# A change to a kernel

A Trainium2 kernel in Tile. Each change is traced through the code before it is run; then its result is given, and at the end why.

## The inputs

From the reference program:

~~~python
D_MODEL = 1024
BATCH = 1
SEQ = 1024
DEPTH = 1
H_R = 8
N_R = 64
C_R = H_R * N_R
DECAY_LORA = 64
AAA_LORA = 64
GATE_LORA = 128
RW_SIZES = (C_R, C_R, C_R, DECAY_LORA, AAA_LORA, GATE_LORA)
RW_COLS = sum(RW_SIZES)
LNX_EPS = 64e-5
H_M = 4
DK_M = 64
DV_M = 128
C_MQK = H_M * DK_M
C_MV = H_M * DV_M
ML_SIZES = (C_MQK, C_MQK, C_MV, C_MV, H_M, H_M)
ML_COLS = sum(ML_SIZES)
QK_CONV = 4
CHUNK = 64
GATE_CAP = 15.0
N_IN = RW_COLS + ML_COLS
D_MIX = C_R + C_MV
D_FF = 2816
FFN_CONV = 3
NORM_EPS = 1e-6
_first_inputs = first_inputs
_narrow_inputs = first_inputs
DEPTH_2 = 2
HEAD_DIM = 64
A_HEADS = 4
B_HEADS = 6
C_Q_HEADS = 6
C_KV_HEADS = 2
C_GROUP = C_Q_HEADS // C_KV_HEADS
A_W = A_HEADS * HEAD_DIM
B_W = B_HEADS * HEAD_DIM
C_W = C_Q_HEADS * HEAD_DIM
C_KV_W = C_KV_HEADS * HEAD_DIM
Q_BLOCK = 128
BAND_BLOCK = 128
SWA_WINDOW = 128
DILATED_PATTERNS = ((128, 1), (512, 4), (2048, 16))
ROPE_THETA = 10000.0
RMS_EPS = 1e-6
IN_COLS = sum(SPLIT_SIZES)
def setup_inputs(seed=0):
    out = dict(first_inputs(seed))
    for name, value in second_inputs(seed + 1).items():
        if name != "x":
            out[name + "_2"] = value
    return out
def setup_inputs(seed=0):
    import zlib
    import numpy as np
    out = dict(_drawn_inputs(seed))
    spreads = {}
    factors = {'norm_g_2': 6.837, 'b_forget_2': 4.22, 'sinks_2': 8.0}
    for name, (base, spread) in spreads.items():
        noise = np.random.default_rng([zlib.crc32(name.encode()), seed]).standard_normal(out[name].shape)
        drawn = base * np.exp(spread * noise) if base else spread * noise
        out[name] = __import__('jax').numpy.asarray(drawn.astype(out[name].dtype))
    for name, factor in factors.items():
        out[name] = (out[name] * factor).astype(out[name].dtype)
    return out
~~~

## The kernel

This version passes the check below. Parts that the changes do not touch are left out, as marked.

~~~python
import math
from contextlib import ExitStack, contextmanager
import numpy as np
import concourse.bacc as bacc
import concourse.bass as bass
import concourse.tile as tile
from concourse import mybir
from concourse.bass_utils import run_bass_kernel_spmd
F32 = mybir.dt.float32
F32R = mybir.dt.float32r
F16 = mybir.dt.float16
BF16 = mybir.dt.bfloat16
I32 = mybir.dt.int32
AF = mybir.ActivationFunctionType
ALU = mybir.AluOpType
AX = mybir.AxisListType
PSUM = bass.MemoryType.PSUM
DRAM = bass.MemoryType.DRAM
T = 1024
D = 1024
NF = 22
NEG = -1.0e30
NW1 = 27
NW2 = 53
_PC = {}
# ... lines 26 to 32 left out
NP = _n
_CC = {}
# ... lines 35 to 40 left out
NC = _n
def constants():
    c = np.zeros((128, NC), np.float32)
    def put(name, a):
        o, w = _CC[name]
        c[:a.shape[0], o:o + w] = a
# ... lines 47 to 85 left out
class Kern:
    def __init__(self, tc, ap, stop=None, dbg=None):
        self.tc, self.nc, self.ap = tc, tc.nc, ap
        self.n = 0
        self.stop, self.dbg = stop, dbg or {}
    def t(self, pool, shape, tag, dt=F32, **kw):
        self.n += 1
        return pool.tile(shape, dt, tag=tag, name=f"{tag}_{self.n}", **kw)
    @contextmanager
    def pools(self, side=None, **kw):
        with ExitStack() as st:
            out = []
            for name, bufs in kw.items():
                self.n += 1
                if name.startswith("ps"):
                    out.append(st.enter_context(self.tc.tile_pool(name=f"{name}{self.n}", bufs=bufs, space=PSUM, side=side)))
                else:
                    out.append(st.enter_context(self.tc.tile_pool(name=f"{name}{self.n}", bufs=bufs, side=side)))
            yield out if len(out) > 1 else out[0]
    def par(self, name, j=0, n=1):
        o, _ = _PC[name]
        return self.pk[:, o + j:o + j + n]
    def cload(self, pool, name, parts=128):
        o, w = _CC[name]
        t = self.t(pool, [parts, w], "c_" + name)
        self.nc.sync.dma_start(t, self.ap["cst"][:parts, o:o + w])
        return t
    def act(self, out, in_, func=AF.Copy, bias=None, scale=1.0, **kw):
        if bias is None:
            self.nc.scalar.activation(out, in_, func, scale=scale, **kw)
        else:
            self.nc.scalar.activation(out, in_, func, bias=bias, scale=scale, **kw)
    def tt(self, out, a, b, op=ALU.mult, eng=None):
        (eng or self.nc.vector).tensor_tensor(out, a, b, op=op)
    def ts(self, out, a, s1, s2=None, op0=ALU.mult, op1=ALU.add, eng=None):
        if s2 is None:
            (eng or self.nc.vector).tensor_scalar(out, a, s1, None, op0=op0)
        else:
            (eng or self.nc.vector).tensor_scalar(out, a, s1, s2, op0=op0, op1=op1)
    def stt(self, out, a, s, b, op0=ALU.mult, op1=ALU.add, **kw):
        self.nc.vector.scalar_tensor_tensor(out, a, s, b, op0=op0, op1=op1, **kw)
    def mm(self, out, lhsT, rhs, start=True, stop=True):
        self.nc.tensor.matmul(out, lhsT, rhs, start=start, stop=stop)
    def tr(self, out, in_, ident):
        self.nc.tensor.transpose(out, in_, ident)
    def rsqrt(self, pool, v, tag):
        sh = list(v.shape)
        y = self.t(pool, sh, tag + "y")
        q = self.t(pool, sh, tag + "q")
        self.ts(y.bitcast(I32), v.bitcast(I32), 1, op0=ALU.logical_shift_right)
        self.ts(y.bitcast(I32), y.bitcast(I32), -1.0, 1597463007.0)
        for _ in range(4):
            self.tt(q, y, y)
            self.stt(q, q, -0.5, v, op0=ALU.mult, op1=ALU.mult)
            self.stt(y, q, 1.5, y, op0=ALU.add, op1=ALU.mult)
        return y
    def wsplit(self, src, n=1024, lo=None):
        raw = self.t(self.wp, [128, 1024], "wraw")
        self.nc.sync.dma_start(raw[:, :n], src)
        hi = self.t(self.wp, [128, 1024], "whi", F32R)
        lw = self.t(self.wp, [128, 1024], "wlo", F32R)
        for o in range(0, n, 512):
            w = min(512, n - o)
            self.act(hi[:, o:o + w], raw[:, o:o + w])
            self.tt(lw[:, o:o + w], raw[:, o:o + w], hi[:, o:o + w], ALU.subtract, eng=lo)
        return hi, lw
    def mm3(self, acc, w, wsl, x, xsl, first, last):
        wh, wl = w[0][wsl], w[1][wsl]
        xh, xl = x[0][xsl], x[1][xsl]
        self.mm(acc, wh, xh, start=first, stop=False)
        self.mm(acc, wh, xl, start=False, stop=False)
        self.mm(acc, wl, xh, start=False, stop=last)
    def proj(self, ps, src, acts, evac, kt=8, tag="acc", lo=None):
        w = self.wsplit(src, kt * 128, lo=lo)
        for hf in range(2):
            acc = self.t(ps, [128, 512], tag)
            for k in range(kt):
                self.mm3(acc, w, np.s_[:, k * 128:(k + 1) * 128], acts[hf], np.s_[:, k, :],
                         k == 0, k == kt - 1)
            evac(hf, acc)
    def new_act(self, pool):
        return (self.t(pool, [128, 8, 512], "act", F32R), self.t(pool, [128, 8, 512], "act", F32R))
    def split(self, hi, lo, src, scale=None, lo_eng=None):
        if scale is None:
            self.act(hi, src)
            self.tt(lo, src, hi, ALU.subtract, eng=lo_eng)
        else:
            self.act(hi, src, scale=scale)
            self.stt(lo, src, scale, hi, op0=ALU.mult, op1=ALU.subtract)
    def run(self):
        tc, nc, ap = self.tc, self.nc, self.ap
        with self.pools(cst=1) as cp:
            self.cp = cp
            self.pk = self.t(cp, [128, NP], "pk")
            nc.sync.dma_start(self.pk, ap["par"])
            self.ident = self.cload(cp, "ident")
            self.ones = self.t(cp, [128, 4], "ones")
            nc.vector.memset(self.ones, 1.0)
            self.identb = self.t(cp, [128, 128], "identb", BF16)
            nc.vector.tensor_copy(self.identb, self.ident)
            self.dp = tc.tile_pool(name="dram", bufs=1, space=DRAM)
            with self.dp as self.dp:
                self.whole()
    def dram(self, shape, tag):
        self.n += 1
        return self.dp.tile(shape, F32, name=f"{tag}_{self.n}", tag=f"{tag}_{self.n}")
    def whole(self):
        with self.pools(wp=2, psp=3) as (self.wp, self.pp):
            yd = [[self.dram([128, 4, 512], "yd") for _ in range(2)] for _ in range(2)]
            self.block1(yd)
    def block1(self, yd):
        nc, ap = self.nc, self.ap
        gR, gK, gV, gL = (self.dram([128, n, T], "pT") for n in (4, 4, 4, 2))
        gQ, gW, gO = (self.dram([128, 4, T], "pT") for _ in range(3))
        gG = self.dram([128, 1, T], "pT")
        where = ([(gR, j) for j in range(4)] + [(gK, j) for j in range(4)] + [(gV, j) for j in range(4)]
                 + [(gL, 0), (gL, 1)] + [(gQ, j) for j in range(4)] + [(gW, j) for j in range(4)]
                 + [(gO, j) for j in range(4)] + [(gG, 0)])
        RW = [12, 13] + list(range(12))
        ML = [26] + list(range(14, 26))
        right = ExitStack()
        with self.pools(stg=2, bcp=1, a1=2) as (stg, bcp, a1):
            BC = self.t(bcp, [128, 2, 512], "BC")
            acts = [None, self.new_act(a1)]
            def unit(j, halves):
                w = self.wsplit(ap["w_in"][j])
                for hf in halves:
                    acc = self.gemm(w, acts[hf])
                    st = self.t(stg, [128, 512], "stage")
                    self.tt(st, acc, BC[:, hf])
                    g, i = where[j]
                    nc.sync.dma_start(g[:, i, hf * 512:hf * 512 + 512], st)
            with self.pools(a0=2) as a0:
                acts[0] = self.new_act(a0)
                with self.pools(x0=4, nrm=2) as (xp, sp):
                    for hf in range(2):
                        self.first_norm(xp, sp, self.pp, hf, acts[hf], BC)
                for j in RW:
                    unit(j, (0,))
                for j in ML:
                    unit(j, (0, 1))
            names = dict(rc=1, rl=2, re=1, ro=1, r2=2, r3=3, rx=1, psm=2, psc=1, pse=1)
            R = dict(zip(names, right.enter_context(self.pools(side="right", **names))))
            rw = self.rwkv(R, gR, gK, gV, gL, yd[0])
            for _ in range(3):
                next(rw)
            self.mlstm(gQ, gW, gO, gG, yd[1])
            for j in RW:
                unit(j, (1,))
        for _ in rw:
            pass
        if self.stop == "mix":
            for i in range(2):
                for hf in range(2):
                    nc.sync.dma_start(
                        self.dbg["yT"].rearrange("(g k p) t -> p g k t", p=128, k=4)[:, i, :, hf * 512:(hf + 1) * 512],
                        yd[i][hf])
            right.close()
            return
        self.rest(yd, right)
    def first_norm(self, xp, sp, ps, hf, acts, BC):
        nc, ap = self.nc, self.ap
        cs = slice(hf * 512, hf * 512 + 512)
        st = self.stats(1)
        g = self.par("norm1", 0, 8)
        for k in range(8):
            x = self.t(xp, [128, 512], "x")
            nc.sync.dma_start(x, ap["xT"][k * 128:(k + 1) * 128, cs])
            self.act(acts[0][:, k], x, scale=g[:, k:k + 1])
            self.stt(acts[1][:, k], x, g[:, k:k + 1], acts[0][:, k], op0=ALU.mult, op1=ALU.subtract)
            self.stat_add(sp, st, x, [None])
        s = self.stat_sum(ps, "p", st)
        v = self.t(sp, [128, 4], "nv")
        self.ts(v, s[:, 0:4], 1.0 / D, 1e-6)
        bc = self.bcast(ps, "p", self.rsqrt(sp, v, "nr"))
        nc.vector.tensor_copy(BC[:, hf], bc)
    def gemm(self, w, act, tag="p"):
        acc = self.t(self.pp, [128, 512], tag)
        for k in range(8):
            self.mm3(acc, w, np.s_[:, k * 128:(k + 1) * 128], act, np.s_[:, k, :], k == 0, k == 7)
        return acc
    def rest(self, yd, right):
        self.psn = None
        ap = self.ap
        xd = [[self.dram([128, 512], "xd") for _ in range(2)] for _ in range(8)]
        F = [None, None]
        with self.pools(acA=2) as self.acA:
            with self.pools(**self.ffn_pools(0)) as P:
                right.close()
                F[0] = self.half1(0, P, self.acA, yd, xd)
                for _ in range(8):
                    next(F[0])
                rs = ExitStack()
                self.acB = rs.enter_context(self.pools(side="right", acB=2))
                with self.pools(side="right", psn=2) as self.psn, self.pools(side="right", **self.ffn_pools(1)) as P1:
                    F[1] = self.half1(1, P1, self.acB, yd, xd)
                    next(F[1])
                    for a0 in F[0]:
                        pass
                    for a1 in F[1]:
                        pass
            acts = [a0, a1]
            self.psn = None
            if self.stop in ("x1", "ffn"):
                rs.close()
                return
            for l in range(2):
                acts, xd = self.layer2(l, acts, xd)
                if self.stop == f"l{l}":
                    break
            rs.close()
    def ffn_pools(self, hf):
        return dict(fx=1, fg=3, fa=1, nrm=1, ol=3, cr=1)
    def half1(self, hf, P, ac, yd, xd):
        nc, ap = self.nc, self.ap
        fx, fg, fa, sp, ol, cr = P
        ps = self.pp
        cs = slice(hf * 512, hf * 512 + 512)
        xs = self.t(fx, [128, 8, 512], "xs")
        y = self.new_act(ac)
        for i in range(2):
            for j in range(4):
                yl = self.t(ol, [128, 512], "xo")
                nc.sync.dma_start(yl, yd[i][hf][:, j])
                self.split(y[0][:, 4 * i + j], y[1][:, 4 * i + j], yl)
        st = self.stats(1)
        self.out_half(ol, sp, self.pp, "p", xs, y, ap["w_out"],
                      lambda c: ap["xT"][c * 128:(c + 1) * 128, cs], st, [None])
        h2 = self.new_act(ac)
        self.norm_fin(sp, self.psn or ps, "n" if self.psn else "p", st, xs, self.par("norm2", 0, 8), h2)
        if self.stop == "x1":
            self.dump(xs, hf)
            yield
            return
        if hf == 0:
            self.carry = self.t(cr, [128, NF, 2], "carry")
        yield
        gf = self.par("normf", 0, 8)
        st = self.stats(2)
        for gi in range(NF // 2):
            G = []
            for f in (2 * gi, 2 * gi + 1):
                a = self.t(fa, [128, 514], "a")
                if hf == 0:
                    nc.vector.memset(a[:, 0:2], 0.0)
                else:
                    nc.vector.tensor_copy(a[:, 0:2], self.carry[:, f])
                acc = self.gemm(self.wsplit(ap["w_up1"][2 * f]), h2)
                self.act(a[:, 2:514], acc)
                if hf == 0:
                    nc.vector.tensor_copy(self.carry[:, f], a[:, 512:514])
                cv = self.t(fa, [128, 512], "cv")
                self.act(cv, a[:, 0:512], AF.Identity, bias=self.par("fb", f), scale=self.par("fw", f))
                for i in (1, 2):
                    self.stt(cv, a[:, i:i + 512], self.par("fw", 22 * i + f), cv)
                self.act(cv, cv, AF.Silu)
                acc = self.gemm(self.wsplit(ap["w_up1"][2 * f + 1]), h2)
                gh = self.t(fg, [128, 512], "gh", F32R)
                gl = self.t(fg, [128, 512], "gl", F32R)
                self.tt(cv, cv, acc)
                self.split(gh, gl, cv)
                G.append((gh, gl))
            for cq in range(2):
                w = self.wsplit(ap["w_dn"][gi * 2 + cq])
                for ci in range(4):
                    acc = self.t(ps, [128, 512], "p")
                    for j in range(2):
                        o = j * 512 + ci * 128
                        self.mm3(acc, w, np.s_[:, o:o + 128], G[j], np.s_[:, :], j == 0, j == 1)
                    c = cq * 4 + ci
                    self.tt(xs[:, c], xs[:, c], acc, ALU.add)
                    if gi == NF // 2 - 1 and self.stop != "ffn":
                        self.stat_add(sp, st, xs[:, c], [None, gf[:, c:c + 1]])
            yield
        if self.stop == "ffn":
            self.dump(xs, hf)
            yield
            return
        gg = self.t(sp, [128, 8], "gg")
        self.tt(gg, gf, self.par("n2", 0, 8))
        s = self.stat_sum(self.psn, "n", st)
        v = self.t(sp, [128, 8], "nv8")
        self.ts(v[:, 0:4], s[:, 0:4], 1.0 / D, 1e-6)
# ... lines 369 to 375 left out
        acts = self.new_act(ac)
        self.scaled(sp, xs, gg, self.bcast(self.psn, "n", rr), acts)
        bc = self.bcast(self.psn, "n", r)
        for c in range(8):
            self.stt(xs[:, c], xs[:, c], gf[:, c:c + 1], bc, op0=ALU.mult, op1=ALU.mult)
            nc.sync.dma_start(xd[c][hf], xs[:, c])
        yield acts
    def dump(self, xs, hf):
        for c in range(8):
            self.nc.sync.dma_start(self.dbg["xT"][c * 128:(c + 1) * 128, hf * 512:hf * 512 + 512], xs[:, c])
    def stats(self, n):
        return [None] * n
    def stat_add(self, sp, st, x, gains):
        for i, g in enumerate(gains):
            sc = 1.0 if g is None else g
            if st[i] is None:
                st[i] = self.t(sp, [128, 512], f"nacc{i}")
                self.act(st[i], x, AF.Square, scale=sc)
            else:
                sq = self.t(sp, [128, 512], "nsq")
                self.act(sq, x, AF.Square, scale=sc)
                self.tt(st[i], st[i], sq, ALU.add)
    def stat_sum(self, ps, tag, st):
        s = self.t(ps, [128, 512], tag)
        for i, acc in enumerate(st):
            for tb in range(4):
                self.mm(s[:, 4 * i + tb:4 * i + tb + 1], acc[:, tb * 128:(tb + 1) * 128], self.ones[:, 0:1])
        return s
    def bcast(self, ps, tag, r):
        bc = self.t(ps, [128, 512], tag)
        for tb in range(4):
            self.mm(bc[:, tb * 128:(tb + 1) * 128], r[:, tb:tb + 1].to_broadcast([128, 128]), self.ident)
        return bc
    def scaled(self, sp, xs, g, bc, acts):
        for k in range(8):
            h = self.t(sp, [128, 512], "nh", bufs=2)
            self.stt(h, xs[:, k], g[:, k:k + 1], bc, op0=ALU.mult, op1=ALU.mult)
            self.split(acts[0][:, k], acts[1][:, k], h)
    def norm_fin(self, sp, ps, tag, st, xs, g, acts):
        s = self.stat_sum(ps, tag, st)
        v = self.t(sp, [128, 4], "nv")
        self.ts(v, s[:, 0:4], 1.0 / D, 1e-6)
        bc = self.bcast(ps, tag, self.rsqrt(sp, v, "nr"))
        self.scaled(sp, xs, g, bc, acts)
    def out_half(self, ol, sp, ps, tag, xs, y, w, xold, st, gains):
        nc = self.nc
        for c in range(8):
            wt = self.wsplit(w[c])
            xo = self.t(ol, [128, 512], "xo")
            nc.sync.dma_start(xo, xold(c))
            acc = self.t(ps, [128, 512], tag)
            for k in range(8):
                self.mm3(acc, wt, np.s_[:, k * 128:(k + 1) * 128], y, np.s_[:, k, :], k == 0, k == 7)
            self.tt(xs[:, c], xo, acc, ALU.add)
            self.stat_add(sp, st, xs[:, c], gains)
    def rwkv(self, R, gR, gK, gV, gL, yd):
        nc, ap = self.nc, self.ap
# ... lines 433 to 460 left out
        S = self.t(R["r2"], [128, 4, 64], "S")
        nc.vector.memset(S, 0.0)
        self.rk = k
        units = {}
        def elementwise(u):
            units[u] = self.rw_elem(R, u, gR, gK, gV, gL)
        def prepare(u):
            units[u].update(self.rw_prep(R, units[u]))
        elementwise(0)
        prepare(0)
        elementwise(1)
        yield
        for u in range(8):
            S, yps = self.rw_chain(R, units[u], S)
            if u + 1 < 8:
                prepare(u + 1)
            self.rw_out(R, units[u], yps, yd, u)
            if u + 2 < 8:
                elementwise(u + 2)
            del units[u]
            yield
    def rw_elem(self, R, u, gR, gK, gV, gL):
        nc = self.nc
        rl, re, r2, r3, pe_ = R["rl"], R["re"], R["r2"], R["r3"], R["pse"]
        kc = self.rk
        gp = nc.gpsimd
        t0 = 128 * u
        def mix(g, n, j0, M, pool=False):
            raw = self.t(rl, [128, 4, 129], "raw")
            if u == 0:
                nc.vector.memset(raw[:, 0:n, 0:1], 0.0)
                nc.sync.dma_start(raw[:, 0:n, 1:129], g[:, :, 0:128])
            else:
                nc.sync.dma_start(raw[:, 0:n], g[:, :, t0 - 1:t0 + 128])
            if pool:
# ... lines 496 to 503 left out
        L = self.t(re, [128, 2, 128], "ML")
        mix(gL, 2, 12, L)
        tw = self.t(re, [64, 128], "tw")
        self.act(tw, L[0:64, 0], AF.Tanh)
        sg = self.t(r3, [128, 128], "sg")
        self.act(sg, L[:, 1], AF.Tanh, scale=0.5)
        self.ts(sg, sg, 0.5, 0.5)
        CUM = self.t(re, [128, 4, 128], "CUM")
        A = self.t(re, [128, 4, 128], "A")
        uw = self.t(pe_, [128, 4, 128], "e")
        for hp in range(4):
            self.mm(uw[:, hp], kc["wup"][0:64, hp * 128:hp * 128 + 128], tw)
        for hp in range(4):
            self.act(CUM[:, hp], uw[:, hp], AF.Tanh, bias=kc["wa0"][:, hp:hp + 1], scale=0.5)
        ua = self.t(pe_, [128, 4, 128], "e")
        for hp in range(4):
            self.mm(ua[:, hp], kc["wup"][64:128, hp * 128:hp * 128 + 128], L[64:128, 0])
        for hp in range(4):
# ... lines 522 to 529 left out
        E1 = self.t(re, [128, 4, 2, 65], "E1")
        nc.vector.memset(E1[:, :, :, 0:1], 1.0)
        self.act(E1[:, :, :, 1:65], ch(CUM), AF.Exp)
        EN = CUM
        self.act(EN, CUM, AF.Exp, scale=-1.0)
        EC = self.t(r3, [128, 2, 4], "EC")
# ... lines 536 to 538 left out
        KA = self.t(re, [128, 4, 128], "KA")
        SQ = self.t(re, [128, 4, 128], "t1")
        for hp in range(4):
# ... lines 542 to 544 left out
        for hp in range(4):
# ... lines 546 to 552 left out
        for hp in range(4):
            self.mm(bc[:, hp], rnb[:, 2 * hp:2 * hp + 2].rearrange("p a b -> p (a b)"), self.ident)
        self.tt(KA, KA, bc)
        AR = self.t(r2, [128, 4, 2, 128], "AR")
        BK = self.t(re, [128, 4, 4, 64], "BK")
# ... lines 558 to 560 left out
        K2 = self.t(re, [128, 4, 128], "t1")
        for hp in range(4):
            self.ts(K2[:, hp], A[:, hp], 1.0, self.par("k_a", hp), op0=ALU.subtract, op1=ALU.mult)
        self.stt(K2, K2, 1.0, Kx, op0=ALU.add, op1=ALU.mult)
        self.tt(BK[:, :, 0:4:3, :], ch(K2), ch(EN), eng=gp)
        Rx = self.t(re, [128, 4, 128], "MK")
        mix(gR, 4, 0, Rx, pool=True)
        self.tt(AR[:, :, :, 64:128], ch(Rx), E1[:, :, :, 1:65], eng=gp)
        V = self.t(re, [128, 4, 128], "V")
        mix(gV, 4, 8, V, pool=True)
        RK = A
        for hp in range(4):
            self.stt(RK[:, hp], Rx[:, hp], self.par("r_k", hp), K2[:, hp], op0=ALU.mult, op1=ALU.mult)
        bp = self.t(pe_, [128, 4, 128], "e")
        self.mm(fl(bp), kc["bones"], fl(RK))
        BON = self.t(r2, [128, 4, 128], "BON")
        self.tt(BON, bp, V)
        return dict(AR=AR, BK=BK, V=V, BON=BON, EC=EC, sg=sg)
    def rw_prep(self, R, U):
        nc = self.nc
        rx, r2, psm = R["rx"], R["r2"], R["psm"]
        kc = self.rk
        gp = nc.gpsimd
        AR, BK, V = U["AR"], U["BK"], U["V"]
        am = kc["am"]
        H = [slice(0, 64), slice(64, 128)]
        fl2 = lambda x: x.rearrange("p a b -> p (a b)")
        AA = self.t(rx, [128, 8, 2, 64], "AA")
        AM = self.t(r2, [128, 8, 2, 64], "AM")
        for hh in range(2):
            for g in range(2):
                apm = self.t(psm, [128, 4, 128], "m")
                for h2 in range(2):
                    for c in range(2):
                        self.mm(apm[:, h2 * 2 + c], fl2(BK[H[hh], 2 * g + h2, 2 * c:2 * c + 2, :]),
                                AR[H[hh], 2 * g + h2, c, :])
                h0 = hh * 4 + 2 * g
                for T_, o in ((AA, 0), (AM, 64)):
                    self.tt(T_[:, h0:h0 + 2].rearrange("p a c t -> p (a c) t"), apm[:, :, o:o + 64],
                            am[:, None, o:o + 64].to_broadcast([128, 4, 64]))
        GA = self.t(rx, [128, 8, 64], "GA", F16)
        GT = self.t(rx, [128, 8, 64], "GT")
        for c in range(2):
            ur = H[1 - c]
            idb = kc["idc"][ur, None, :].to_broadcast([64, 8, 64])
            self.tt(GA[ur], idb, AA[ur, :, c, :], ALU.add)
            self.tt(GT[ur], idb, AA[ur, :, c, :], ALU.subtract, eng=gp)
        def prod(lhs, rhs):
            p = self.t(psm, [128, 8, 64], "m")
            for h in range(8):
                for ur in H:
                    self.mm(p[ur, h], lhs[ur, h], rhs[ur] if len(rhs.shape) == 2 else rhs[ur, h])
            return p
        bc8 = lambda m: m[:, None, :].to_broadcast([128, 8, 64])
        Y = self.t(rx, [128, 8, 64], "Y16", F16)
        self.tt(Y, prod(GA, kc["id16"]), bc8(kc["lvl"][:, 0]))
        X = self.t(rx, [128, 8, 64], "X16", F16)
        self.tt(X, GA, bc8(kc["lvlx"]), eng=gp)
        UV = self.t(r2, [128, 2, 4, 128], "UV")
        pv = self.t(psm, [128, 4, 128], "m")
        for hp in range(4):
            self.tr(pv[:, hp], V[:, hp], self.ident)
        for c in range(2):
            self.act(UV[H[c], c], pv[H[c]])
        BT = self.t(r2, [128, 2, 4, 128], "BT")
        for c in range(2):
            pb = self.t(psm, [128, 4, 128], "m")
            for hp in range(4):
                self.tr(pb[:, hp], fl2(BK[:, hp, 2 * c:2 * c + 2, :]), self.ident)
            self.act(BT[:, c], pb)
        for li in range(1, 6):
            Z = self.t(rx, [128, 8, 64], "Z16", F16)
# ... lines 633 to 635 left out
            if li < 5:
                Y = self.t(rx, [128, 8, 64], "Y16", F16)
                X = self.t(rx, [128, 8, 64], "X16", F16)
            else:
                Y = self.t(rx, [128, 8, 64], "Yf")
                X = self.t(rx, [128, 8, 64], "Xf")
            self.act(Y, py)
            self.act(X, px)
        AV = self.t(r2, [128, 4, 128], "AV")
        pav = self.t(psm, [128, 4, 128], "m")
        for c in range(2):
            for h in range(8):
                hh, hp = h // 4, h % 4
                self.mm(pav[H[1 - c], hp, hh * 64:hh * 64 + 64], AA[H[c], h, c, :], UV[H[c], c, hp, hh * 64:hh * 64 + 64])
        self.act(AV, pav)
        idb = bc8(kc["idc"])
        Xb = self.t(rx, [128, 8, 64], "Xb", BF16)
        gp.tensor_copy(Xb, X)
        E = self.t(rx, [128, 8, 64], "E", BF16)
        self.tt(E, idb, prod(GT, Y), ALU.subtract)
        self.tt(Y, Y, prod(Xb, E), ALU.add)
        self.tt(X, X, prod(E, Xb), ALU.add)
        E = self.t(rx, [128, 8, 64], "E", BF16)
        self.tt(E, idb, prod(GT, Y), ALU.subtract)
        Xb = self.t(rx, [128, 8, 64], "Xb", BF16)
        self.act(Xb, X)
        TT = self.t(r2, [128, 8, 64], "TT")
        self.tt(TT, X, prod(E, Xb), ALU.add)
        return dict(AM=AM, UV=UV, AV=AV, TT=TT, BT=BT)
    def rw_chain(self, R, U, S):
        nc = self.nc
        rx, r2, psc, psu = R["rx"], R["r2"], R["psc"], R["pse"]
        AR, EC, AM, UV, AV, TT, BT = (U[n] for n in ("AR", "EC", "AM", "UV", "AV", "TT", "BT"))
        H = [slice(0, 64), slice(64, 128)]
        P = self.t(psc, [128, 2, 8, 64], "P")
        for c in range(2):
            ur, yr = H[1 - c], H[c]
            for hp in range(4):
                for hh in range(2):
                    self.mm(P[ur, hh, hp], AR[H[hh], hp, c, 0:64], S[H[hh], hp])
            RH = self.t(rx, [128, 4, 2, 64], "RH")
            self.tt(RH[ur].rearrange("p a h t -> p h a t"), P[ur, :, 0:4],
                    AV[ur].rearrange("p a (h t) -> p h a t", t=64), ALU.add)
            pu = self.t(psu, [128, 4, 128], "e")
            for hp in range(4):
                for hh in range(2):
                    self.mm(pu[ur, hp, hh * 64:hh * 64 + 64], TT[ur, hh * 4 + hp], RH[ur, hp, hh])
            self.act(UV[ur, c], pu[ur])
            psn = self.t(psu, [128, 4, 64], "e")
            for hp in range(4):
                for hh in range(2):
                    self.mm(psn[H[hh], hp], BT[:, c, hp, H[hh]], UV[:, c, hp, H[hh]])
            Sn = self.t(r2, [128, 4, 64], "S")
            self.tt(Sn, S, psn, ALU.add)
            self.tt(Sn, Sn, EC[:, c, :, None].to_broadcast([128, 4, 64]))
            for hp in range(4):
                for hh in range(2):
                    self.mm(P[yr, hh, 4 + hp], AR[H[hh], hp, c, 64:128], S[H[hh], hp], True, False)
                    self.mm(P[yr, hh, 4 + hp], AM[:, hh * 4 + hp, c, :], UV[:, c, hp, H[hh]], False, True)
            S = Sn
        YS = self.t(R["ro"], [128, 8, 64], "YS")
        self.act(YS.rearrange("p (a h) t -> p h a t", h=2), P[:, :, 4:8])
        return S, YS
    def rw_out(self, R, U, YS, yd, u):
        nc = self.nc
        ro, pe_ = R["ro"], R["pse"]
        gp = nc.gpsimd
        mu = self.t(ro, [128, 8], "ymu")
        nc.vector.tensor_reduce(mu, YS, axis=AX.X, op=ALU.add)
        self.ts(mu, mu, 1.0 / 64)
        self.tt(YS, YS, mu[:, :, None].to_broadcast([128, 8, 64]), ALU.subtract, eng=gp)
        YQ = self.t(ro, [128, 8, 64], "YQ")
        self.act(YQ, YS, AF.Square)
        va = self.t(ro, [128, 8], "yva")
        nc.vector.tensor_reduce(va, YQ, axis=AX.X, op=ALU.add)
        self.ts(va, va, 1.0 / 64, 64e-5)
        rs = self.rsqrt(ro, va, "yr")
        self.tt(YS, YS, rs[:, :, None].to_broadcast([128, 8, 64]), eng=gp)
        pyt = self.t(pe_, [128, 4, 128], "e")
        for hp in range(4):
            self.tr(pyt[:, hp], YS[:, 2 * hp:2 * hp + 2].rearrange("p a b -> p (a b)"), self.ident)
        YO = self.t(ro, [128, 4, 128], "YQ")
        for hp in range(4):
            self.act(YO[:, hp], pyt[:, hp], AF.Identity, bias=self.par("lnx_b", hp), scale=self.par("lnx_w", hp))
        self.tt(YO, YO, U["BON"], ALU.add, eng=gp)
        pg = self.t(pe_, [128, 4, 128], "e")
        for hp in range(4):
            self.mm(pg[:, hp], self.rk["wug"][:, hp * 128:(hp + 1) * 128], U["sg"])
        self.tt(YO, YO, pg)
        nc.sync.dma_start(yd[u // 4][:, :, u % 4 * 128:u % 4 * 128 + 128], YO)
    def log1p(self, pool, e, tag):
        sh = list(e.shape)
        d = self.t(pool, sh, tag + "d")
        self.ts(d, e, 2.0, op0=ALU.add)
        self.nc.vector.reciprocal(d, d)
        s = self.t(pool, sh, tag + "s")
        self.tt(s, e, d)
        s2 = self.t(pool, sh, tag + "s2")
        self.tt(s2, s, s)
        p = self.t(pool, sh, tag + "p")
        self.ts(p, s2, 1.0 / 17)
        for k in (15, 13, 11, 9, 7, 5, 3):
            self.stt(p, p, 1.0 / k, s2, op0=ALU.add, op1=ALU.mult)
        self.stt(p, p, 1.0, s, op0=ALU.add, op1=ALU.mult)
        self.ts(p, p, 2.0)
        return p
    def mlstm(self, gQ, gW, gO, gG, yd):
        psm = self.pp
        with self.pools(mc=1) as mc:
            with self.pools(mr=1) as mr:
                G = self.ml_gates(mc, mr, psm, gG)
            with self.pools(mx=1, my=2) as (mx, my):
                self.ml_blocks(mc, mx, my, psm, G, gQ, gW, gO, yd)
    def ml_gates(self, mc, mr, psm, gG):
        nc, ap = self.nc, self.ap
        trikf = self.cload(mr, "trik")
        trik = self.t(mc, [128, 128], "trikb", BF16)
        nc.vector.tensor_copy(trik, trikf)
        sel4 = self.cload(mc, "sel4", 4)
        g0 = self.t(mr, [128, 2, 32], "g0")
        for i in range(2):
            for h in range(4):
                nc.sync.dma_start(g0[h * 32:(h + 1) * 32, i],
                                  gG[4 * i + h:4 * i + h + 1, 0].rearrange("h (b t) -> (h b) t", t=32))
# ... lines 760 to 776 left out
        I, LF, Mx = (self.t(mr, [4, T], n) for n in ("gI", "gF", "gM"))
# ... lines 778 to 782 left out
        nc.vector.tensor_tensor_scan(Mx, LF, I, 0.0, op0=ALU.add, op1=ALU.max)
        BM = self.t(mc, [4, T], "BM")
        nc.vector.tensor_tensor_scan(BM, msk.rearrange("p a b -> p (a b)"), LF, 0.0, op0=ALU.mult, op1=ALU.add)
        blk = lambda x: x.rearrange("p (c t) -> p c t", t=128)
        TK = self.t(mc, [128, 8, 4, 4], "TK")
        DEC = self.t(mc, [128, 4, 8], "DEC")
        def tokens(i, q):
            ptk = self.t(psm, [128, 8, 4], "p")
            for tb in range(8):
                self.tr(ptk[:, tb], q[:, tb * 128:(tb + 1) * 128], self.ident[0:4, 0:4])
            nc.vector.tensor_copy(TK[:, :, i], ptk)
# ... lines 794 to 815 left out
    def ml_blocks(self, mc, mx, my, psm, G, gQ, gW, gO, yd):
# ... lines 817 to 820 left out
        C = self.t(my, [128, 2, 130], "C")
        nc.vector.memset(C, 0.0)
        for tb in range(8):
# ... lines 824 to 838 left out
            QK = self.t(my, [128, 4, 128], "QK")
# ... lines 840 to 848 left out
            SO = self.t(mx, [128, 4, 128], "SO")
# ... lines 850 to 852 left out
            DT = self.t(mx, [128, 4, 128], "DT")
            pb = self.t(psm, [128, 512], "p")
            for h in range(4):
                self.mm(pb[:, h * 128:(h + 1) * 128], sel4[:, h * 128:(h + 1) * 128], BM[:, ts_], True, False)
                self.mm(pb[:, h * 128:(h + 1) * 128], self.identb, trik, False, True)
            for h in range(4):
                self.act(DT[:, h], pb[:, h * 128:(h + 1) * 128], AF.Exp, bias=TK[:, tb, 0, h:h + 1])
            pk = self.t(psm, [128, 2, 128], "p")
            for j in range(2):
                self.tr(pk[:, j], QK[:, 2 + j], self.ident)
            KW = self.t(mx, [128, 4, 64], "KW")
            self.tt(KW, pk.rearrange("p j (h d) -> p (j h) d", d=64),
                    TK[:, tb, 1, :, None].to_broadcast([128, 4, 64]))
            SD = self.t(mx, [128, 4, 128], "SD")
            for i in range(2):
                pr = slice(i * 64, i * 64 + 64)
                pst = self.t(psm, [128, 2, 128], "p")
                for h2 in range(2):
                    self.mm(pst[:, h2], QK[pr, 2 + h2], QK[pr, h2])
                self.stt(SD[:, i:4:2], pst, 0.125, DT[:, i:4:2], op0=ALU.mult, op1=ALU.mult)
            NUM = self.t(mx, [128, 4, 130], "NUM")
            for i in range(2):
                pr = slice(i * 64, i * 64 + 64)
                pq = self.t(psm, [128, 2, 130], "p")
                for h2 in range(2):
                    self.mm(pq[:, h2, 0:129], QK[pr, h2], C[pr, h2, 0:129])
# ... lines 879 to 881 left out
            Cn = self.t(my, [128, 2, 130], "C")
            pcs = self.t(psm, [128, 2, 130], "p")
            for h in range(4):
                h2, i = h // 2, h % 2
# ... lines 886 to 890 left out
            for h2 in range(2):
                pn = self.t(psm, [128, 2, 130], "p")
                for i in range(2):
                    self.mm(pn[:, i, 0:129], SD[:, h2 * 2 + i], V1[:, h2 * 2 + i, 0:129])
                self.tt(NUM[:, 2 * h2:2 * h2 + 2, 0:129], NUM[:, 2 * h2:2 * h2 + 2, 0:129], pn[:, :, 0:129], ALU.add)
            C = Cn
            den = self.t(mx, [128, 4, 1], "den")
            self.stt(den, NUM[:, :, 128:129], -1.0, NUM[:, :, 128:129], op0=ALU.mult, op1=ALU.max)
            self.tt(den, den, TK[:, tb, 2, :, None], ALU.max)
            nc.vector.reciprocal(den, den)
            HN = self.t(mx, [128, 4, 128], "HN")
            self.tt(HN, NUM[:, :, 0:128], den.to_broadcast([128, 4, 128]))
            SQ = self.t(mx, [128, 4, 128], "th")
            self.act(SQ, HN, AF.Square)
            va = self.t(mx, [128, 4], "va")
            nc.vector.tensor_reduce(va, SQ, axis=AX.X, op=ALU.add)
            self.ts(va, va, 1.0 / 128, 1e-6)
            rs = self.rsqrt(mx, va, "mr")
            self.tt(HN, HN, rs[:, :, None].to_broadcast([128, 4, 128]))
            ph = self.t(psm, [128, 4, 128], "p")
            for h in range(4):
                self.tr(ph[:, h], HN[:, h], self.ident)
            YO = self.t(mx, [128, 4, 128], "YO")
            for h in range(4):
                self.act(YO[:, h], ph[:, h], scale=self.par("mh", h))
            self.tt(YO, YO, SO)
            nc.sync.dma_start(yd[tb // 4][:, :, tb % 4 * 128:tb % 4 * 128 + 128], YO)
    def proj_group(self, units, acts):
        ws = [self.wsplit(src) for src, _ in units]
        for hf in range(2):
            for w, (_, evac) in zip(ws, units):
                acc = self.t(self.pp, [128, 512], "p")
                for k in range(8):
                    self.mm3(acc, w, np.s_[:, k * 128:(k + 1) * 128], acts[hf], np.s_[:, k, :], k == 0, k == 7)
                evac(hf, acc)
    def layer2(self, l, acts, xd):
        nc, ap = self.nc, self.ap
        W = ap["w_in2"][l]
        yd = [self.dram([128, T], "yd") for _ in range(8)]
        with self.pools(side="right", ac1=1, at=2, as_=3, ap=2, av=2, ak=2, psS=2, pst=2, pso=1) as P:
            self.attn(l, acts, yd, P)
        if self.stop == f"att{l}":
            for c in range(8):
                nc.sync.dma_start(self.dbg["yT"][c * 128:(c + 1) * 128], yd[c])
        with self.pools(side="right", m2=1) as m2p:
            m2 = [(self.t(m2p, [128, 8, 512], "mh", F32R), self.t(m2p, [128, 8, 512], "ml", F32R)), None]
            with self.pools(gm=1) as gm:
                mg = self.t(gm, [128, 8, T], "mg")
                with self.pools(side="right", gy=4, gs=2, psg=5) as (gy, gs, ps):
                    self.gates(l, acts, yd, mg, gy, gs, ps, m2[0])
                m2[1] = self.new_act(self.acB)
                for k in range(8):
                    self.split(m2[1][0][:, k], m2[1][1][:, k], mg[:, k, 512:1024], scale=0.5)
            with self.pools(side="right", xs=2, ol=3, nrm=2, pso=5) as (xp, ol, sp, ps):
                acts2, xd2 = [None, None], None
                if l == 0:
                    xd2 = [[self.dram([128, 512], "xd") for _ in range(2)] for _ in range(8)]
                for hf in range(2):
                    cs = slice(hf * 512, hf * 512 + 512)
                    st = self.stats(1)
                    xs = self.t(xp, [128, 8, 512], "xs")
                    self.out_half(ol, sp, ps, "acc", xs, m2[hf], ap["w_out2"][l], lambda c: xd[c][hf], st, [None])
                    if l == 0:
                        for c in range(8):
                            nc.sync.dma_start(xd2[c][hf], xs[:, c])
                        acts2[hf] = self.new_act(self.acB if hf else self.acA)
                        self.norm_fin(sp, ps, "acc", st, xs, self.par("n2", 8, 8), acts2[hf])
                    else:
                        s = self.stat_sum(ps, "acc", st)
                        v = self.t(sp, [128, 4], "nv")
                        self.ts(v, s[:, 0:4], 1.0 / D, 1e-6)
                        bc = self.bcast(ps, "acc", self.rsqrt(sp, v, "nr"))
                        g = self.par("final", 0, 8)
                        for c in range(8):
                            self.stt(xs[:, c], xs[:, c], g[:, c:c + 1], bc, op0=ALU.mult, op1=ALU.mult)
                            nc.sync.dma_start(ap["out"][c * 128:(c + 1) * 128, cs], xs[:, c])
        return acts2, xd2
    def gates(self, l, acts, yd, mg, gy, gs, ps, m2):
        nc, ap = self.nc, self.ap
        W = ap["w_in2"][l]
        br = ((2, 3, ap["w_brb"][l], 1), (0, 2, ap["w_bra"][l], 0), (5, 3, ap["w_brc"][l], 2))
        for b_, (y0, ny, wb, bi) in enumerate(br):
            Y = []
            for j in range(ny):
                yr = self.t(gs, [128, T], "yr")
                nc.sync.dma_start(yr, yd[y0 + j])
                yh = self.t(gy, [128, T], "yh", F32R)
                yl = self.t(gy, [128, T], "yl", F32R)
                self.split(yh, yl, yr)
                Y.append((yh, yl))
            nct = 4 if ny == 2 else 2
            wt = None
            for c in range(8):
                if c % nct == 0:
                    wt = self.wsplit(wb[c // nct], ny * nct * 128)
                ths = []
                def ev_g(hf, acc):
                    th = self.t(gs, [128, 512], "th", bufs=3)
                    self.act(th, acc, AF.Tanh, scale=0.5)
                    ths.append(th)
                self.proj(self.pp, W[_G0 + bi * 8 + c], acts, ev_g, tag="p")
                for hf in range(2):
                    cs = slice(hf * 512, hf * 512 + 512)
                    acc = self.t(ps, [128, 512], "acc")
                    for j in range(ny):
                        o = j * nct * 128 + (c % nct) * 128
                        self.mm3(acc, wt, np.s_[:, o:o + 128], Y[j], np.s_[:, cs], j == 0, j == ny - 1)
                    if b_ == 0:
                        self.stt(mg[:, c, cs], ths[hf], 1.0, acc, op0=ALU.add, op1=ALU.mult)
                    else:
                        self.stt(ths[hf], ths[hf], 1.0, acc, op0=ALU.add, op1=ALU.mult)
                        self.tt(mg[:, c, cs], mg[:, c, cs], ths[hf], ALU.add)
                        if b_ == 2 and hf == 0:
                            self.split(m2[0][:, c], m2[1][:, c], mg[:, c, cs], scale=0.5)
    def attn(self, l, acts, yd, P):
        nc, ap = self.nc, self.ap
        c1, at, ast, app, av, ak, psS, pst, pso = P
        W = ap["w_in2"][l]
        stripb = self.cload(c1, "stripb")
# ... lines 1010 to 1019 left out
        def heads(units, rope, scale, kind):
            if kind == "q":
                QA = self.t(ak, [128, T], "QA", F32R)
                QB = self.t(ak, [128, T], "QB", F32R)
# ... lines 1024 to 1056 left out
        def vtok():
            V = self.t(av, [128, 8, 128], "V")
            def ev(hf, acc):
                vf = self.t(at, [128, 512], "qf", bufs=3)
                self.act(vf, acc)
                pv = self.t(pst, [128, 4, 128], "t")
                for i in range(4):
                    self.tr(pv[:, i], vf[:, i * 128:(i + 1) * 128], self.ident)
                self.act(V[:, hf * 4:hf * 4 + 4], pv)
            return ev, V
        def silu(p):
            sz = self.t(app, [128, T], "sz", bufs=1)
            def ev(hf, acc):
                cs = slice(hf * 512, hf * 512 + 512)
                self.act(sz[:, cs], acc, AF.Tanh, scale=0.5)
                self.stt(sz[:, cs], sz[:, cs], 1.0, acc, op0=ALU.add, op1=ALU.mult)
            return ev, sz
        def attend(Q, Ks, V, vcol, strips, nkb0, diag, tq, sinks=None):
            ON = []
# ... lines 1076 to 1131 left out
            def ev_f(hf, acc):
                self.act(fr[:, hf * 512:hf * 512 + 512], acc)
# ... lines 1134 to 1161 left out
        def project(kind, hp):
# ... lines 1163 to 1174 left out
            if kind == "C":
                if hp == 0:
                    shared["K"], shared["V"] = K, V
                K, V = shared["K"], shared["V"]
# ... lines 1179 to 1202 left out
        for p, (kind, hp) in enumerate(pairs):
# ... lines 1204 to 1215 left out
IN_SHAPES = {
# ... lines 1217 to 1222 left out
def _units(w, kt, nc_):
    k, c = w.shape
    n = c // (nc_ * 128)
    return np.ascontiguousarray(
        w.reshape(kt, 128, n, nc_ * 128).transpose(2, 1, 0, 3).reshape(n, 128, kt * nc_ * 128))
# ... lines 1228 to 1231 left out
    def put(name, a):
        c, w = _PC[name]
        par[:, c:c + w] = np.asarray(a).reshape(-1, 128).T
# ... lines 1235 to 1247 left out
    wp = np.zeros((1024, NW1 * 128), np.float32)
# ... lines 1249 to 1261 left out
        qa, ka, va, fa, za, qb, kb, vb, zb, qc, kc, vc, zc, ga, gb, gc = s
# ... lines 1263 to 1271 left out
def kernel(**inputs):
    arrays = layout(inputs)
    nc = bacc.Bacc("TRN2", target_bir_lowering=False, num_devices=1)
    ap = {n: nc.dram_tensor("in_" + n, s, F32, kind="ExternalInput").ap() for n, s in IN_SHAPES.items()}
    ap["out"] = nc.dram_tensor("out", (D, T), F32, kind="ExternalOutput").ap()
    with tile.TileContext(nc, schedule_with_timeline_sim=True) as tc:
        Kern(tc, ap).run()
    r = run_bass_kernel_spmd(nc, [{"in_" + n: arrays[n] for n in IN_SHAPES}], core_ids=[0])
    return np.ascontiguousarray(r.results[0]["out"].T).reshape(1, T, D)
~~~

## The check

Each version is built for the chip and then run in the instruction-level simulator with its race detector on. The run must end, and the outputs must be finite and agree with the reference within bounds. A version can fail by a data race, a semaphore race, a deadlock, NaN or inf, wrong values, a read of memory that it has not written, or a refusal by the build. The simulator fills memory that was never written with NaN and refuses most reads of bytes that still belong to an earlier tile. Tile gives a tile its slot at its first write; tiles of one tag take their slots in the order in which the code first writes them, while other ready work may be reordered; a deadlock over slots is found when the kernel is built.

## Change 1, to the kernel above

~~~diff
--- before.py
+++ after.py
@@ -190,7 +190,7 @@
         self.n += 1
         return self.dp.tile(shape, F32, name=f"{tag}_{self.n}", tag=f"{tag}_{self.n}")
     def whole(self):
-        with self.pools(wp=2, psp=3) as (self.wp, self.pp):
+        with self.pools(wp=2, psp=2) as (self.wp, self.pp):
             yd = [[self.dram([128, 4, 512], "yd") for _ in range(2)] for _ in range(2)]
             self.block1(yd)
     def block1(self, yd):
@@ -295,10 +295,10 @@
                     break
             rs.close()
     def ffn_pools(self, hf):
-        return dict(fx=1, fg=3, fa=1, nrm=1, ol=3, cr=1)
+        return dict(fx=1, fg=3, fa=1, nrm=1, ol=2, cr=1, psd=1 if hf == 0 else 2)
     def half1(self, hf, P, ac, yd, xd):
         nc, ap = self.nc, self.ap
-        fx, fg, fa, sp, ol, cr = P
+        fx, fg, fa, sp, ol, cr, psd = P
         ps = self.pp
         cs = slice(hf * 512, hf * 512 + 512)
         xs = self.t(fx, [128, 8, 512], "xs")
@@ -348,7 +348,7 @@
             for cq in range(2):
                 w = self.wsplit(ap["w_dn"][gi * 2 + cq])
                 for ci in range(4):
-                    acc = self.t(ps, [128, 512], "p")
+                    acc = self.t(psd, [128, 512], "d")
                     for j in range(2):
                         o = j * 512 + ci * 128
                         self.mm3(acc, w, np.s_[:, o:o + 128], G[j], np.s_[:, :], j == 0, j == 1)
@@ -474,9 +474,9 @@
             S, yps = self.rw_chain(R, units[u], S)
             if u + 1 < 8:
                 prepare(u + 1)
-            self.rw_out(R, units[u], yps, yd, u)
             if u + 2 < 8:
                 elementwise(u + 2)
+            self.rw_out(R, units[u], yps, yd, u)
             del units[u]
             yield
     def rw_elem(self, R, u, gR, gK, gV, gL):
@@ -573,7 +573,7 @@
             self.stt(RK[:, hp], Rx[:, hp], self.par("r_k", hp), K2[:, hp], op0=ALU.mult, op1=ALU.mult)
         bp = self.t(pe_, [128, 4, 128], "e")
         self.mm(fl(bp), kc["bones"], fl(RK))
-        BON = self.t(r2, [128, 4, 128], "BON")
+        BON = self.t(r3, [128, 4, 128], "BON")
         self.tt(BON, bp, V)
         return dict(AR=AR, BK=BK, V=V, BON=BON, EC=EC, sg=sg)
     def rw_prep(self, R, U):
@@ -664,7 +664,7 @@
         return dict(AM=AM, UV=UV, AV=AV, TT=TT, BT=BT)
     def rw_chain(self, R, U, S):
         nc = self.nc
-        rx, r2, psc, psu = R["rx"], R["r2"], R["psc"], R["pse"]
+        rx, r2, psc = R["rx"], R["r2"], R["psc"]
         AR, EC, AM, UV, AV, TT, BT = (U[n] for n in ("AR", "EC", "AM", "UV", "AV", "TT", "BT"))
         H = [slice(0, 64), slice(64, 128)]
         P = self.t(psc, [128, 2, 8, 64], "P")
@@ -676,17 +676,15 @@
             RH = self.t(rx, [128, 4, 2, 64], "RH")
             self.tt(RH[ur].rearrange("p a h t -> p h a t"), P[ur, :, 0:4],
                     AV[ur].rearrange("p a (h t) -> p h a t", t=64), ALU.add)
-            pu = self.t(psu, [128, 4, 128], "e")
             for hp in range(4):
                 for hh in range(2):
-                    self.mm(pu[ur, hp, hh * 64:hh * 64 + 64], TT[ur, hh * 4 + hp], RH[ur, hp, hh])
-            self.act(UV[ur, c], pu[ur])
-            psn = self.t(psu, [128, 4, 64], "e")
+                    self.mm(P[ur, hh, hp], TT[ur, hh * 4 + hp], RH[ur, hp, hh])
+            self.act(UV[ur, c].rearrange("p a (h t) -> p h a t", t=64), P[ur, :, 0:4])
             for hp in range(4):
                 for hh in range(2):
-                    self.mm(psn[H[hh], hp], BT[:, c, hp, H[hh]], UV[:, c, hp, H[hh]])
+                    self.mm(P[H[hh], 0, hp], BT[:, c, hp, H[hh]], UV[:, c, hp, H[hh]])
             Sn = self.t(r2, [128, 4, 64], "S")
-            self.tt(Sn, S, psn, ALU.add)
+            self.tt(Sn, S, P[:, 0, 0:4], ALU.add)
             self.tt(Sn, Sn, EC[:, c, :, None].to_broadcast([128, 4, 64]))
             for hp in range(4):
                 for hh in range(2):
@@ -740,8 +738,7 @@
         self.ts(p, p, 2.0)
         return p
     def mlstm(self, gQ, gW, gO, gG, yd):
-        psm = self.pp
-        with self.pools(mc=1) as mc:
+        with self.pools(mc=1, psl=1) as (mc, psm):
             with self.pools(mr=1) as mr:
                 G = self.ml_gates(mc, mr, psm, gG)
             with self.pools(mx=1, my=2) as (mx, my):
@@ -910,7 +907,7 @@
             ph = self.t(psm, [128, 4, 128], "p")
             for h in range(4):
                 self.tr(ph[:, h], HN[:, h], self.ident)
-            YO = self.t(mx, [128, 4, 128], "YO")
+            YO = self.t(mx, [128, 4, 128], "SD")
             for h in range(4):
                 self.act(YO[:, h], ph[:, h], scale=self.par("mh", h))
             self.tt(YO, YO, SO)
@@ -927,7 +924,7 @@
         nc, ap = self.nc, self.ap
         W = ap["w_in2"][l]
         yd = [self.dram([128, T], "yd") for _ in range(8)]
-        with self.pools(side="right", ac1=1, at=2, as_=3, ap=2, av=2, ak=2, psS=2, pst=2, pso=1) as P:
+        with self.pools(side="right", ac1=1, at=2, as_=3, ap=2, av=2, ak=2, psS=2, pst=2, pso=2) as P:
             self.attn(l, acts, yd, P)
         if self.stop == f"att{l}":
             for c in range(8):
@@ -936,12 +933,12 @@
             m2 = [(self.t(m2p, [128, 8, 512], "mh", F32R), self.t(m2p, [128, 8, 512], "ml", F32R)), None]
             with self.pools(gm=1) as gm:
                 mg = self.t(gm, [128, 8, T], "mg")
-                with self.pools(side="right", gy=4, gs=2, psg=5) as (gy, gs, ps):
+                with self.pools(side="right", gy=4, gs=2, psg=6) as (gy, gs, ps):
                     self.gates(l, acts, yd, mg, gy, gs, ps, m2[0])
                 m2[1] = self.new_act(self.acB)
                 for k in range(8):
                     self.split(m2[1][0][:, k], m2[1][1][:, k], mg[:, k, 512:1024], scale=0.5)
-            with self.pools(side="right", xs=2, ol=3, nrm=2, pso=5) as (xp, ol, sp, ps):
+            with self.pools(side="right", xs=2, ol=3, nrm=2, pso=6) as (xp, ol, sp, ps):
                 acts2, xd2 = [None, None], None
                 if l == 0:
                     xd2 = [[self.dram([128, 512], "xd") for _ in range(2)] for _ in range(8)]
~~~

### Trace

1. Hunks in order.
   - `psp=3` becomes 2.
   - `ffn_pools` drops `ol` to 2 and adds `psd` (1 or 2); the down-projection accumulator moves from `ps` tag "p" to `psd` tag "d".
   - `rw_out` moves behind `elementwise(u + 2)`; `BON` moves from r2 to r3.
   - `rw_chain` drops `pu` and `psn` and reuses `P[..., 0:4]`.
   - `mlstm` gets its own one-slot PSUM pool `psl`.
   - mLSTM's `YO` takes tag "SD".
   - `pso` in `layer2` goes 1 to 2, `psg` 5 to 6, the last `pso` 5 to 6.

2. PSUM banks; the Trainium skill's PSUM page gives 8 banks of 2 KiB per partition.
   - `P` is 2*8*64*4 = 4096 bytes, two banks. The right stack is psm 2 + psc 2 + pse 1 = 5.
   - During `mlstm`: psp 2 + psl 1 + 5 = 8.
   - At `with self.pools(**self.ffn_pools(0))`, before `right.close()`: 2 + psd 1 + 5 = 8, psl being closed.
   - With half 1 open: 2 + 1 + psn 2 + psd 2 = 7.
   - Attention: the old total 3 + 2 + 2 + 1 was already 8, so each pool has one one-bank tag; now 2 + 2 + 2 + 2 = 8.
   - Gates and tail: 2 + 6 = 8.
   
   All fit.

3. Names. "psd" and "psl" start with "ps", so `pools` puts them in PSUM. The dict order fx, fg, fa, nrm, ol, cr, psd matches `fx, fg, fa, sp, ol, cr, psd = P`. `pools(mc=1, psl=1)` yields a two-element list, so `as (mc, psm)` unpacks.

4. SBUF. BON grows by 4*128*4 = 2048 bytes on the right. During `mlstm` the dropped "YO" tag with mx=1 returns 2048. While `ffn_pools(0)` overlaps the right stack, `ol` returns 2048. The peaks cannot grow there. In the stretch after `mlstm` closes, its pools are gone, so 2 KiB has room.

5. Does psp=2 starve a user? `gemm` gives one tile, consumed by the following `tt` or `act`. `first_norm` has `s`, read into `v` before `bc` is first written: at most two. `out_half` consumes `acc` per c. `proj` evacuates per half. `attend` and `heads` are partly left out. The printed users never hold three.

6. Does psl=1 deadlock? In `ml_blocks` for one tb: `pb` is read by the four Exp activations, then `pk` by the KW `tt`, then `pst` twice, each read by `stt` before the next. `pq` has its reader in lines left out. `pcs` is written next, its reader also left out, then `pn` twice, each added into NUM, then `ph`. No printed reader of an earlier "p" tile needs a later one. `ptk` in `tokens` is copied before the next. The rest of `ml_gates` is left out. Nothing printed forms a cycle.

7. "SD" reuse, mx=1. First write of SD(tb) is `stt(SD[:, i:4:2]...)`; its last printed read is the `pn` matmuls. YO(tb) is first written after `ph`, which depends on NUM. SD(tb+1) waits for the DMA that reads YO(tb), which waits on nothing later. Shapes are equal, [128, 4, 128]. The order SD, YO, SD, YO is acyclic.

8. Reordered `rw_out`.
   - u=0: elementwise 0 and 1 are done; elementwise(2) writes BON slot 3 of 3 and sg slot 3 of 3 while unit 0's are unread. Then rw_out(0) reads them.
   - u=1: elementwise(3) takes the slots of unit 0, released by rw_out(0).
   - u=5: elementwise(7) takes unit 4's slots, released by rw_out(4).
   - u=6 and 7: no elementwise.
   
   Had BON stayed in r2 there would be a cycle; `BON = self.t(r3, ...)` removes it. AR(u+2) needs AR(u), last read in `rw_chain(u)`, earlier. `V` with re=1 is read by `rw_prep(u+1)` earlier and is not read by `rw_out`. YS(u), with ro=1, stays until rw_out(u), before the next chain. Tag "e" with one slot: `bp` is read by the BON `tt`, then `pyt`, then `pg`, each consumed before its successor.

9. `rw_chain` data, c=0: ur = 64..127, yr = 0..63.
   - `P[ur, hh, hp] = AR·S`; RH reads both banks.
   - `mm(P[ur, hh, hp], TT..., RH...)` overwrites those columns. It needs RH, so every earlier value was read.
   - `act(UV[ur, c].rearrange("p a (h t) -> p h a t"), P[ur, :, 0:4])`: shapes [64, 2, 4, 64] on both sides, h=hh and a=hp, the old layout `hp, hh*64`.
   - `P[H[hh], 0, hp]` gets BT·UV on both halves; it needs all of UV[:, c], hence the act.
   - `Sn = S + P[:, 0, 0:4]`: all 128 partitions by 4 by 64 were just written, with one PSUM operand, which is legal for VectorE.
   
   c=1 swaps the halves; its AR·S write to `P[ur...]` follows Sn's read. Columns 4..7 are never touched by these, and `YS` reads 0..63 from c=0 and 64..127 from c=1. Complete.

10. Do the new start=True matmuls clear bits of an open group? The y group is AR·S with start, then AM·UV without. The skill's PSUM page says a first matmul clears bits over the bank and written quadrants, not data. BT·UV writes bank 0 in yr's quadrants, where y lives. In code order it precedes all y matmuls of that c, and the next c's pu and BT·UV come after y has closed; closed sums keep their data. Could y's AR·S be hoisted before BT·UV, its bits then being cleared? It shares bank 0 of the same tensor, and Tile keeps two TensorE accesses of one bank in queue order. Sn also reads bank 0 between, and engine pairs on a bank are serialized. Closed for bank 0. Bank 1 receives no BT·UV at all.

11. Two row tiles in one bank, which Tile does not separate beyond queue order. AR·S uses row tile H[hh] into bank hh, so the banks differ. The new pu matmul uses row tile ur into both banks. For c=0, bank 0 has AR·S from rows 0..63 and then pu from rows 64..127 in the same quadrants. Between them stands the RH `tt`, whose completion pu waits on. For c=1, bank 1 has AR·S from rows 64..127 and then pu from rows 0..63: the same `tt` separates them. After pu, y's AR·S for hh=1 at c=1 uses rows 64..127 in bank 1; the `act` reading `P[ur, :, 0:4]` touches both banks and stands between as a read by another engine, so it must finish first. BT·UV is a full 128-row matmul, not another row tile, as is AM·UV. Closed.

12. Down projection. `acc` in psd, tag "d": two mm3 calls with start at j==0 and stop at j==1, then `tt` into xs. One slot serialises the ci for half 0, no cycle. `self.psn` is still set when each half reaches its final `stat_sum`. With ol=2, each "xo" is consumed by its split or add.

13. Weighing. Every printed place closes. The riskiest new access is `P[H[hh], 0, hp]` overwriting live columns beside the y sums; `self.act(UV[ur, c]..., P[ur, :, 0:4])` and the Sn `tt` order it. What remains is a second live "p" tile in the left-out mLSTM gate lines, or a third in the attention lines, which would be a build deadlock. The forecast is a pass.

Verdict before the run: it passes the check (chance of passing: 85 in 100).

### Result

The version passed the check.

## Why change 1 passed

A near version deadlocked:

~~~text
DeadlockException: Deadlock detected!
Tile sg_546_3733 (needed by I-3734, InstActivation from kernel.py::115) is waiting for a slot of tag 'sg' of pool 'r3239' (bufs=3); all of that tag's slots are held by sg_262_1687, sg_350_2293, sg_444_2991.
Tile MK_567_3827 (needed by I-3830, InstTensorTensor from kernel.py::119) is waiting for a slot of tag 'MK' of pool 're236' (bufs=1); all of that tag's slots are held by MK_554_3766.
Tile e_476_3132 (needed by I-3133, InstMatmult from kernel.py::130) is waiting for a slot of tag 'e' of pool 'pse243' (bufs=1); all of that tag's slots are held by e_469_3102.
[cut]
~~~

From that version to this one:

~~~diff
--- before.py
+++ after.py
@@ -296,5 +296,5 @@
             rs.close()
     def ffn_pools(self, hf):
-        return dict(fx=1, fg=3, fa=1, nrm=1, ol=3, cr=1, psd=1 if hf == 0 else 2)
+        return dict(fx=1, fg=3, fa=1, nrm=1, ol=2, cr=1, psd=1 if hf == 0 else 2)
     def half1(self, hf, P, ac, yd, xd):
         nc, ap = self.nc, self.ap
@@ -574,5 +574,5 @@
         bp = self.t(pe_, [128, 4, 128], "e")
         self.mm(fl(bp), kc["bones"], fl(RK))
-        BON = self.t(r2, [128, 4, 128], "BON")
+        BON = self.t(r3, [128, 4, 128], "BON")
         self.tt(BON, bp, V)
         return dict(AR=AR, BK=BK, V=V, BON=BON, EC=EC, sg=sg)
@@ -908,5 +908,5 @@
             for h in range(4):
                 self.tr(ph[:, h], HN[:, h], self.ident)
-            YO = self.t(mx, [128, 4, 128], "YO")
+            YO = self.t(mx, [128, 4, 128], "SD")
             for h in range(4):
                 self.act(YO[:, h], ph[:, h], scale=self.par("mh", h))
~~~

The easiest place to break was the new order in `rwkv`: `elementwise(u + 2)` now runs before `rw_out(u)`, and `rw_out` is what reads `U["BON"]` and `U["sg"]`. At u=0, units 0, 1 and 2 each hold a BON at once, so three slots are needed. `BON = self.t(r3, [128, 4, 128], "BON")` gives three. `sg` was already in r3.

The near version kept BON in r2. BON(2) then needs the slot of BON(0), which only `self.tt(YO, YO, U["BON"], ALU.add, eng=gp)` in `rw_out(0)` releases. That line comes after `pyt`, of tag "e" with one slot, and "e" is first written in code order. The `bp` of `elementwise(2)` stands before `pyt` and holds the slot until `self.tt(BON, bp, V)`, which waits for BON(2). That closes the cycle.

The message fits. `e_476_3132` waits on a single "e" slot held by `e_469_3102`. Its writer, line 130, is the transpose in `tr`, and the only printed transpose into tag "e" is `pyt`; seven tile names before `pyt` in code order stands `bp`. The `sg` and `MK` waits are likely later units queued behind it. The printed part is cut before any BON line, but of the three lines that differ only the BON line gives a tag more slots. That slots are granted in order of first write comes from the stated check; that a slot is freed after its last reader is inferred from the holders in the message.

On a chip. No chip run of this version is shown, and a pass in the simulator leaves that open.

The trace in hindsight. The forecast was right. Step 8 decided it: it counted BON's three slots and named the r2 cycle, though without the link through tag "e". Step 11 is right that the `act` stands between pu and y's AR·S for hh=1: AR·S reads AR and S alone, not UV, so in bank 1 it waits for the `act` only because Tile serializes two engines on one bank of a tensor. Steps 5 and 6 rested partly on left-out lines; the pass settles those doubts for the build and simulator.

To carry over. When a consumer is moved behind a later producer, recount how many units of each tile it reads are alive together, and check whether a one-slot tag shared by both turns a missing slot into a cycle.
